# A change to a kernel

A Trainium2 kernel in Tile. Each change is traced through the code before it is run; then its result is given, and at the end why.

## The inputs

From the reference program:

~~~python
D_MODEL = 2048
BATCH = 1
SEQ = 512
DEPTH = 1
HEAD_DIM = 128
N_HEADS_A = 8
N_HEADS_B = 8
D_A = N_HEADS_A * HEAD_DIM
D_B = N_HEADS_B * HEAD_DIM
D_MIX = D_A + D_B
Q_RANK = 512
IDX_HEADS = 16
IDX_DIM = 64
TOPK_MAX = 256
N_BUCKETS = 32
MAX_DISTANCE = 128
Q_BLOCK = 128
N_GROUPS = 4
EXPERTS_PER_GROUP = 8
N_EXPERTS = N_GROUPS * EXPERTS_PER_GROUP
EXPERT_TOPK = 2
D_EXPERT = 512
MOE_BLOCK = 128
N_MOD = 6
EPS = 1e-6
IN_COLS = (Q_RANK, HEAD_DIM, HEAD_DIM, IDX_DIM, IDX_HEADS, D_B, D_B, D_B)
D_IN = sum(IN_COLS)
kernel_name = "hymba_dsa_stickbreak_hmoe_layer"
_drawn_inputs = setup_inputs
def setup_inputs(seed: int = 0) -> dict:
    key = jax.random.key(seed)
    ks = jax.random.split(key, 24)
    f = jnp.float32
    nrm = lambda k, shape, s: jax.random.normal(k, shape, f) * s
    L, D = DEPTH, D_MODEL
    return {
        "x": nrm(ks[0], (BATCH, SEQ, D), 1.0),
        "c": nrm(ks[1], (BATCH, D), 1.0),
        "w_mod": nrm(ks[2], (L, D, N_MOD * D), 0.5 * D ** -0.5),
        "b_mod": nrm(ks[3], (L, N_MOD * D), 0.02),
        "ln1_g": 1.0 + nrm(ks[4], (L, D), 0.02),
        "w_in": nrm(ks[5], (L, D, D_IN), D ** -0.5),
        "q_norm_g": 1.0 + nrm(ks[6], (L, Q_RANK), 0.02),
        "w_q_up": nrm(ks[7], (L, Q_RANK, D_A + IDX_HEADS * IDX_DIM), Q_RANK ** -0.5),
        "q_gain": 1.0 + nrm(ks[8], (L, HEAD_DIM), 0.02),
        "k_gain": 1.0 + nrm(ks[9], (L, HEAD_DIM), 0.02),
        "rel_bias": nrm(ks[10], (N_BUCKETS, N_HEADS_A), 0.5),
        "gn_a": 1.0 + nrm(ks[11], (L, D_A), 0.02),
        "gn_b": 1.0 + nrm(ks[12], (L, D_B), 0.02),
        "w_out": nrm(ks[13], (L, D_MIX, D), D_MIX ** -0.5),
        "ln2_g": 1.0 + nrm(ks[14], (L, D), 0.02),
        "router_g": nrm(ks[15], (L, D, N_GROUPS), D ** -0.5),
        "router_e": nrm(ks[16], (L, D, N_EXPERTS), D ** -0.5),
        "w_gate": nrm(ks[17], (L, N_EXPERTS, D, D_EXPERT), D ** -0.5),
        "w_up": nrm(ks[18], (L, N_EXPERTS, D, D_EXPERT), D ** -0.5),
        "w_down": nrm(ks[19], (L, N_EXPERTS, D_EXPERT, D), D_EXPERT ** -0.5),
    }
def setup_inputs(seed=0):
    import zlib
    import numpy as np
    out = dict(_drawn_inputs(seed))
    spreads = {}
    factors = {'ln1_g': 4.006,
     'q_norm_g': 4.74,
     'q_gain': 8.0,
     'k_gain': 8.0,
     'gn_a': 8.0,
     'gn_b': 7.873,
     'ln2_g': 4.507}
    for name, (base, spread) in spreads.items():
        noise = np.random.default_rng([zlib.crc32(name.encode()), seed]).standard_normal(out[name].shape)
        drawn = base * np.exp(spread * noise) if base else spread * noise
        out[name] = __import__('jax').numpy.asarray(drawn.astype(out[name].dtype))
    for name, factor in factors.items():
        out[name] = (out[name] * factor).astype(out[name].dtype)
    return out
~~~

## The kernel

This version passes the check below. Parts that the changes do not touch are left out, as marked.

~~~python
import math
from contextlib import ExitStack
import numpy as np
import concourse.bass as bass
import concourse.tile as tile
from concourse import mybir
from concourse.bass import ds
from concourse._compat import with_exitstack
F32 = mybir.dt.float32
F32R = mybir.dt.float32r
BF = mybir.dt.bfloat16
I32 = mybir.dt.int32
AF = mybir.ActivationFunctionType
OP = mybir.AluOpType
AX = mybir.AxisListType
PSUM = bass.MemoryType.PSUM
P = 128
S = 512
D = 2048
HD = 128
NA = 848
NE = 32
EPS = 1e-6
NEG = -1e30
SEL = -3e38
CAP = 64
# ... lines 27 to 34 stand in the diff
RATES = (1.2, 1.4, 1.1, 1.5, 0.6, 0.95, 0.2, 0.8, 0.65)
# ... lines 36 to 42 stand in the diff
    def __init__(self, n):
        self.q, self.owed, self.k = [[] for _ in range(n)], 0.0, 0
    def add(self, lane, *gs):
        self.q[lane] += gs
    def tick(self, n=1.0):
        self.owed += n * len(self.q)
        while self.owed >= 1:
            self.owed -= 1
            q = self.q[self.k]
            self.k = (self.k + 1) % len(self.q)
            if q and next(q[0], StopIteration) is StopIteration:
# ... lines 54 to 60 left out
def tile_hybrid_layer(ctx: ExitStack, tc, A, out, dbg=None):
    nc = tc.nc
    x, xT, w_mod, w_in, w_q_up, rel_bias, w_out = (
        A[k] for k in ("x", "xT", "w_mod", "w_in", "w_q_up", "rel_bias", "w_out"))
    w_gate, w_up, w_down = A["w_gate"], A["w_up"], A["w_down"]
    sm = ctx.enter_context(tc.tile_pool(name="sm", bufs=1))
    big = ctx.enter_context(tc.tile_pool(name="big", bufs=23))
    ps = ctx.enter_context(tc.tile_pool(name="ps", bufs=4, space=PSUM))
    ctx.enter_context(tc.manual_schedule())
    def slot(shape, dt=F32, name="b"):
        t = big.tile(shape, dt, name=name, tag="b")
        return t
    def bank(tag, name, dt=F32):
        t = ps.tile([P, 512], dt, name=name, tag=tag)
        return t
    V, G, T, SC, Q = nc.vector, nc.gpsimd, nc.tensor, nc.scalar, nc.sync
    def act(o, i, f=AF.Copy, **kw):
        return SC.activation(o, i, f, **kw)
    def mm(o, l, r, start, stop, skip=False):
        return T.matmul(o, l, r, start=start, stop=stop, skip_group_check=skip)
    def debug(name, ap):
        if dbg is not None and name in dbg:
            G.dma_start(dbg[name], ap)
    def k2(shape, name, dt=F32):
        t = sm.tile(shape, dt, name=name, tag="k2", bufs=4)
        return t
    vecs = sm.tile([P, NV], F32, name="vecs")
    cst = sm.tile([P, NC_], F32, name="cst")
    ohd = k2([32, 384], "ohd")
    relb = sm.tile([32, 8], F32, name="relb")
    Q.dma_start(vecs, A["vecs"])
    xt = []
    def load_x(c):
        t = slot([P, 4, S], name=f"xt{c}")
# ... lines 95 to 97 left out
    G.dma_start(cst, A["cst"])
    G.dma_start(ohd, A["ohd"])
    G.dma_start(relb, rel_bias)
    ident = cst[:, C_ID:C_ID + 128]
# ... lines 102 to 105 left out
    ones, mones = (t.to_broadcast([P, P]) for t in (one1, mone1))
# ... lines 107 to 109 left out
    cmask = cst[:, C_CM:C_CM + 128]
    ustrict = cst[:, C_US:C_US + 128]
# ... lines 112 to 116 left out
    V.tensor_scalar(sil, sil, 1.0, None, op0=OP.add)
    V.reciprocal(sil, sil)
    V.tensor_tensor(sil, sil, vecs[:, V_C:V_C + 16], op=OP.mult)
    def rstd(o, i, n):
        act(o, i, AF.Ln, scale=1.0 / n, bias=eps)
        act(o, o, AF.Exp, scale=-0.5)
        t = sm.tile(list(o.shape), F32, name="rt", tag="tmp", bufs=3)
        V.scalar_tensor_tensor(t, i, n * EPS, o, op0=OP.add, op1=OP.mult)
        V.scalar_tensor_tensor(t, t, 1.0 / n, o, op0=OP.mult, op1=OP.mult)
        V.tensor_scalar(t, t, -0.5, 1.5, op0=OP.mult, op1=OP.add)
        V.tensor_tensor(o, o, t, op=OP.mult)
# ... lines 128 to 138 left out
    def src(it):
        k = it[0]
        if k == "m":
            _, v, c, q = it
            if c is None:
                return w_mod_v[:, q, v * D:v * D + D], [P, D]
            o, n, r = PIECES[c]
            return w_mod_v[:, r * q:r * q + r, v * D + o:v * D + o + n], [P, r, n]
        if k == "A":
            _, c, h = it
            return w_in_v[c][:, h, :, 0:NA], [P, 2, NA]
        if k == "B":
            _, n, c = it
# ... lines 152 to 154 left out
        if k == "O":
            _, c, q = it
# ... lines 157 to 161 left out
        if it[1] >= NE - 2:
            return w_dc_v[it[1]][..., 512 * it[2]:512 * it[2] + 512], [P, 4, 512]
        return w_d_v[it[1], it[2]], [P, D]
    PIECES = tuple((256 * d, 256, 8) for d in range(8))
    items = []
    def halves(w):
        return [w] if w[0] == "A" else [w + (0,), w + (1,)]
    for d, (o, n, r) in enumerate(PIECES):
        mod = [("m", v, d, q) for v in (SH1, SC1) for q in range(16 // r)]
        es = [(o // 512, o % 512 // 256 + e) for e in range(n // 256)]
        wa, wb = ([k + e for e in es] for k in (("A",), ("B", 2)))
# ... lines 173 to 177 left out
    def spread(ws, n):
        ws = [p for w in ws for p in halves(w)]
        for k, w in enumerate(ws):
            items.append(w)
            for _ in range(n * (k + 1) // len(ws) - n * k // len(ws)):
# ... lines 183 to 185 left out
    work.update({f"O{k}": [("O", c, q) for q in range(a, b)] for k, (c, a, b) in enumerate(OSEG)})
# ... lines 187 to 189 left out
    n_phase1 = len(items)
    for n in range(NE // 2):
        items += [(k, 2 * n + r, c) for k in "gud" for c in range(4) for r in range(2)]
    raw, begun, n_loaded = {}, set(), 0
    def load_to(n):
        nonlocal n_loaded
        while n_loaded < min(n, len(items)):
            it = items[n_loaded]
            n_loaded += 1
            if it[0] in "BQO":
                it = it[:-1]
                if it in begun:
                    continue
                begun.add(it)
            ap, shape = src(it)
            t = slot(shape, name="w_" + "_".join(map(str, it)))
            if it[0] == "B":
                for e in range(2):
                    Q.dma_start(t[:, e], ap[:, e])
            else:
                Q.dma_start(t, ap)
            raw[it] = t
# ... lines 212 to 220 left out
    def gemv(acc, w, s, cut, first):
        lo, hi = slice(0, cut), slice(cut, acc.shape[-1])
        if first:
            V.tensor_scalar(acc[:, lo], w[:, lo], s, None, op0=OP.mult)
            act(acc[:, hi], w[:, hi], AF.Identity, scale=s)
        else:
            V.scalar_tensor_tensor(acc[:, lo], w[:, lo], s, acc[:, lo], op0=OP.mult, op1=OP.add)
            act(w[:, hi], w[:, hi], AF.Identity, scale=s)
            G.tensor_tensor(acc[:, hi], acc[:, hi], w[:, hi], op=OP.add)
    def mod_chunk(v, c, q, lag):
        w = raw.pop(("m", v, c, q))
        if c is None:
            if q == 0:
                accs[v] = slot([P, D], name=f"accv{v}")
                if v in (G1, G2):
                    G.memset(accs[v], 0.0)
                    G.dma_start(accs[v][0:1], A["b_gate"][int(v == G2):int(v == G2) + 1])
# ... lines 238 to 243 left out
        if q == 0:
            accs[v, c] = k2([P, n], f"acc{v}{c}") if v == SH1 and c else bank("at", f"md{v}{c}")
        acc = accs[v, c]
        for i in range(r):
            s = sil[:, r * q + i:r * q + i + 1]
            if v == SC1 or c == 0:
                k = 32 * (i % 4)
                mm(acc[k:k + 32, :n], s.to_broadcast([P, 32]), w[:, i], q == 0 and i < 4, r * q + i >= 12, True)
            else:
                gemv(acc, w[:, i], s, n * SHARE // 16, q == 0 and i == 0)
    def first_cols(c):
        o, n, _ = PIECES[c]
        return n // 256, slice(o // 128, (o + n) // 128)
    def turned(v, c):
        pb = accs.pop((v, c))
        e, k = first_cols(c)
        row = sm.tile([P, 256 * e], F32, name="row", tag="tmp", bufs=3)
        act(row, pb[:, :256 * e])
        yield
        for m in range(e):
            for j in range(2):
                T.transpose(pb[:, 256 * m + 128 * j:256 * m + 128 * j + 128],
                            row[:, 256 * m:256 * m + 256].rearrange("r (p j) -> r j p", j=2)[:, j], ident)
        dst, bo = ((sh1, V_SH1), (a1, V_SC1))[v == SC1]
        V.tensor_reduce(dst[:, k], pb[:, :256 * e].rearrange("p (j i r) -> p j r i", i=4, r=32)[:, :, 0], axis=AX.X, op=OP.add)
        V.tensor_tensor(dst[:, k], dst[:, k], vecs[:, bo + k.start:bo + k.stop], op=OP.add)
        if v == SC1:
            V.scalar_tensor_tensor(a1[:, k], a1[:, k], 1.0, vecs[:, V_LN1 + k.start:V_LN1 + k.stop],
                                   op0=OP.add, op1=OP.mult)
    def sh1_done(c):
        pb, acc = bank("at", f"sh1{c}"), accs.pop((SH1, c))
        e, k = first_cols(c)
        l = acc.rearrange("p (m q j) -> p m j q", m=e, j=2)
        for m in range(e):
            for j in range(2):
                for q in range(4):
                    qs = slice(32 * q, 32 * q + 32)
                    mm(pb[qs, 2 * m + j:2 * m + j + 1], l[:, m, j, qs], one1, True, True)
        V.tensor_tensor(sh1[:, k], pb[:, :2 * e], vecs[:, V_SH1 + k.start:V_SH1 + k.stop], op=OP.add)
    def mod_done(v, c, acc):
        pb = bank("at", f"md{v}{c}")
        if v in (G1, G2):
            mm(pb, ones, acc, True, True)
            act(acc, pb)
            rowv[v] = accs[v]
            return
        l = acc.rearrange("p (q j) -> p j q", j=4)
        for j in range(4):
            for q in range(4):
                qs = slice(32 * q, 32 * q + 32)
                mm(pb[qs, j:j + 1], l[:, j, qs], one1, True, True)
        cs = slice(4 * c, 4 * c + 4)
        bo, dst = {SC2: (V_SC2, a2), SH2: (V_SH2, sh2)}[v]
        V.tensor_tensor(dst[:, cs], pb[:, :4], vecs[:, bo + 4 * c:bo + 4 * c + 4], op=OP.add)
        if v == SC2:
            V.scalar_tensor_tensor(dst[:, cs], dst[:, cs], 1.0, vecs[:, V_LN2 + 4 * c:V_LN2 + 4 * c + 4],
                                   op0=OP.add, op1=OP.mult)
    hH, hL = [], []
    def split(src_t, shape, name):
        h, l = slot(shape, F32R, name=name + "H"), slot(shape, F32R, name=name + "L")
        act(h, src_t)
        V.tensor_tensor(l, src_t, h.bitcast(F32), op=OP.subtract)
        return h, l
    def make_h(c, j):
        if j == 0:
            hH.append(slot([P, 4, S], F32R, name=f"h{c}H"))
            hL.append(slot([P, 4, S], F32R, name=f"h{c}L"))
# ... lines 311 to 319 left out
    def w_chunk(it):
        if it[0] == "A":
# ... lines 322 to 325 left out
        t = slot([P, 2, 2, 512], F32R, name="hl")
# ... lines 327 to 332 left out
    def advance(it, lag):
        nonlocal n_done
        target = it if isinstance(it, int) else items.index(it)
        while n_done <= target:
            load_to(n_done + 1 + AHEAD)
# ... lines 338 to 343 left out
        load_to(n_done + AHEAD)
    rb = sm.tile([P, S], F32, name="rb", tag="rb", bufs=2)
    pss = bank("at", "xss")
# ... lines 347 to 349 left out
    load_to(6)
    for c in range(4):
        sq = slot([P, 4, S], name=f"xsq{c}")
        act(sq, xt[c], AF.Square)
        sr = sm.tile([P, S], F32, name="sqr", tag="tmp", bufs=3)
        V.tensor_reduce(sr, sq.rearrange("p j t -> p t j"), axis=AX.X, op=OP.add)
        mm(pss, ones, sr, c == 0, c == 3)
    rstd(rb, pss, D)
    def times_rb(c, js, eng):
        for j in js:
            eng.tensor_tensor(xt[c][:, j], xt[c][:, j], rb, op=OP.mult)
    times_rb(0, range(2), V)
    for c in (2, 3):
        times_rb(c, range(4), G)
    pb = bank("at", "b31")
    mm(pb[:8, :384], relb, ohd, True, True)
    brow = k2([8, 384], "brow")
# ... lines 367 to 369 left out
    V.tensor_copy(identb, ident)
    V.tensor_scalar(smaskb, ustrict, -NEG, NEG, op0=OP.mult, op1=OP.add)
    V.tensor_scalar(negU, ustrict, -1.0, None, op0=OP.add)
    dram = ctx.enter_context(tc.tile_pool(name="dram", bufs=1, space=bass.MemoryType.DRAM))
    bd = dram.tile([8, 384], F32, name="bd")
    G.dma_start(bd, brow)
    tb = []
    def make_tb():
        hank = slot([P, 8, 256], name="hank")
        G.dma_start(hank, bass.AP(tensor=bd.tensor, offset=bd.offset, ap=[[1, P], [384, 8], [1, 256]]))
# ... lines 380 to 404 left out
    def piece(d):
        o, n, _ = PIECES[d]
# ... lines 407 to 409 left out
        A, B = ({e: HL.pop(k + (e,)) for e in es} for k in (("A", c), ("B", 2, c)))
        first, last = d == 0, d == len(PIECES) - 1
# ... lines 412 to 423 left out
        pb = bank("at", "ka")
# ... lines 425 to 477 left out
    for _ in prepare(0):
# ... lines 479 to 483 left out
        for _ in piece(d):
            next(nxt, None)
        for _ in nxt:
# ... lines 487 to 492 left out
    def chain_a():
        pc = bank("at", "cqss")
# ... lines 495 to 522 left out
        V.scalar_tensor_tensor(kp, kp, kq, rk, op0=OP.mult, op1=OP.mult)
# ... lines 524 to 537 left out
    def main_b(n, c, h):
        wH, wL = HL.pop(("B", n, c, h))
        if c == 0 and h == 0:
            mbanks["b"] = [bank("mm", f"B{n}{i}") for i in range(4)]
        pm = mbanks["b"]
        for i in range(4):
            for jj in range(2):
                j = 2 * h + jj
                first, last = c == 0 and j == 0, c == 3 and j == 3
                a, b = hH[c][:, j], hL[c][:, j]
                s = slice(128 * i, 128 * i + 128)
                if n < 4:
                    mm(pm[i], wH[:, jj, s], a, first, False)
                    mm(pm[i], wH[:, jj, s], b, False, False)
                    mm(pm[i], wL[:, jj, s], a, False, last)
                else:
                    mm(pm[i], a[:, s], wH[:, jj], first, False)
                    mm(pm[i], a[:, s], wL[:, jj], False, False)
                    mm(pm[i], b[:, s], wH[:, jj], False, last)
            if c == 3 and h == 1:
                lst = (qb, kb, vb)[n // 2]
                if i == 0:
                    lst[n % 2] = slot([P, 4, S], name=f"B{n}")
# ... lines 561 to 567 left out
    def main_q(n, h):
        wH, wL = HL.pop(("Q", n, h))
        if h == 0:
            mbanks["b"] = [bank("mm", f"Q{n}{i}") for i in range(4)]
        pm = mbanks["b"]
        for i in range(4):
            for jj in range(2):
                j = 2 * h + jj
                a, b = cqH[0][:, j], cqL[0][:, j]
                s = slice(128 * i, 128 * i + 128)
# ... lines 578 to 580 left out
            if h == 1:
                lst = qi if n >= 2 else qa
                if i == 0:
                    lst[n % 2] = slot([P, 4, S], name=f"Q{n}")
# ... lines 585 to 588 left out
    def q_norm(n):
        pq = bank("at", "qss")
        for i in range(4):
            sq = sm.tile([P, S], F32, name="qsq", tag="tmp", bufs=3)
# ... lines 593 to 602 left out
    def index(i):
        W = 128 * (i + 1)
        sel[i] = acc = k2([P, W], f"sel{i}")
        G.memset(acc[:, :W - 128], 0.0)
        G.tensor_copy(acc[:, W - 128:], cmask)
        for hh in range(16):
            pb = bank("at", "ix")
            r = slice(64 * (hh % 2), 64 * (hh % 2) + 64)
            mm(pb[:, :W], qi[hh // 8][r, (hh // 2) % 4, 128 * i:128 * i + 128], kidx[r, :W], True, True)
            yield
            rt = sm.tile([P, S], F32, name="rt", tag="tmp", bufs=3)
            act(rt[:, :W], pb[:, :W], AF.Relu, scale=absw[:, i, hh:hh + 1])
            V.scalar_tensor_tensor(acc, rt[:, :W], sgnw[:, i, hh:hh + 1], acc, op0=OP.mult, op1=OP.add)
        debug(f"score{i}", acc)
        indexed[i] = True
        yield
    def topk(i):
# ... lines 620 to 622 left out
        acc = sel[i]
        for r in range(16):
            m8 = sm.tile([P, 8], F32, name="m8", tag="m8", bufs=2)
            V.max(out=m8, in_=acc)
            V.match_replace(out=acc, in_to_replace=m8, in_values=acc, imm_value=SEL)
            yield
        V.tensor_scalar(acc, acc, SEL, NEG, op0=OP.not_equal, op1=OP.mult)
        selected[i] = True
        yield
    def dsa(i, hp):
        W = 128 * (i + 1)
        ts = slice(128 * i, 128 * i + 128)
# ... lines 635 to 637 left out
        both = slot([P, 2, 2, S], name="lg")
        lg, pT = both[:, 0], both[:, 1].rearrange("p a b -> p (a b)").rearrange("p (b n) -> p b n", b=4)
        nm = sm.tile([P, 6], F32, name="nm", tag="nm", bufs=2)
        mk = cmask if i == 0 else sel[i]
        for hh in range(2):
            pb = bank("at", "lgp")
            mm(pb[:, :W], qa[g][:, h0 + hh, ts], kp[:, :W], True, True)
            yield
            V.scalar_tensor_tensor(lg[:, hh, :W], pb[:, :W], rq[:, g, h0 + hh, i:i + 1], mk,
                                   op0=OP.mult, op1=OP.add)
# ... lines 648 to 651 left out
        V.reduce_max(out=nm[:, 0:2], in_=lg[:, :, :W], axis=AX.X, negate=True)
        yield
        for hh in range(2):
            act(lg[:, hh, :W], lg[:, hh, :W], AF.Exp, bias=nm[:, hh:hh + 1], accum_out=nm[:, 2 + hh:3 + hh])
# ... lines 656 to 660 left out
        for b in range(0, i + 1, 2):
            n = min(2, i + 1 - b)
            pb = bank("at", "pTp")
            for k in range(n):
                for hh in range(2):
                    T.transpose(pb[:, 256 * k + 128 * hh:256 * k + 128 * hh + 128],
                                lg[:, hh, 128 * (b + k):128 * (b + k) + 128], ident)
# ... lines 668 to 670 left out
        po = bank("at", "po")
        for b in range(i + 1):
            mm(po[:, :256], nat[:, b, 0:128], pT[:, b], b == 0, b == i)
        yield
        act(qa[g][:, h0:h0 + 2, ts], po[:, :256].rearrange("p (h t) -> p h t", h=2))
# ... lines 676 to 678 left out
    pk = [slice(o, o + 512 - 128 * j) for j, o in enumerate((0, 512, 896, 1152))]
    todo, weighed = list(range(8)), []
    def stick(h):
# ... lines 682 to 684 left out
        buf = slot([P, 1664], name="st")
        tot = buf[:, 1152:1664]
        for js in ((2, 3), (1,), (0,)):
            o = pk[js[0]].start
            at = {j: slice(pk[j].start - o, pk[j].stop - o) for j in js}
            n = at[js[-1]].stop
            z = bank("at", "z")[:, :n]
            for j in js:
                zj = z[:, at[j]]
# ... lines 694 to 703 left out
            if js == (2, 3):
                mm(z[:, 128:256], mones, e[:, 256:384], False, False, True)
                G.tensor_tensor(tot[:, 384:], e[:, 128:256], e[:, 256:384], op=OP.add)
            else:
                mm(z[:, 128:], mones, tot[:, 128 * js[0] + 128:], False, False, True)
            for j in js:
                mm(z[:, at[j]], negU, e[:, at[j]], False, j == js[-1], True)
            if js == (1,):
                G.tensor_tensor(tot[:, 256:], tot[:, 256:], e[:, 128:], op=OP.add)
            if js[0]:
                G.tensor_copy(tot[:, 128 * js[0]:128 * js[0] + 128], e[:, 0:128])
# ... lines 715 to 718 left out
    def stick_pv(h, buf):
        g, hh = divmod(h, 4)
        po = bank("at", "pob")
        for j in (3, 2, 1, 0):
            mm(po[:, 128 * j:], vb[g][:, j, 128 * hh:128 * hh + 128], buf[:, pk[j]], j == 3, j == 0, True)
        yield
        act(qb[g][:, hh], po)
        if ssb[g] is None:
            ssb[g] = k2([P, S], f"ssb{g}")
            act(ssb[g], po, AF.Square)
        else:
            t = sm.tile([P, S], F32, name="sqt", tag="tmp", bufs=3)
            act(t, po, AF.Square)
            G.tensor_tensor(ssb[g], ssb[g], t, op=OP.add)
# ... lines 733 to 738 left out
    def sticks(left=0):
        while stick_left[0] > left:
            if weighed and vb_done[weighed[0][0] // 4]:
                yield from stick_pv(*weighed.pop(0))
            elif len(todo) > left and opened[0] < room() and kb_done[todo[0] // 4] and qb_done[todo[0] // 4]:
                yield from stick(todo.pop(0))
# ... lines 745 to 748 left out
    def norm_o(n, o, gn):
        while (dsa_left, stick_left)[n][0]:
            yield
        if n == 0:
            ss = [k2([P, S], "ssa")]
            act(ss[0], o[0][:, 0], AF.Square)
            for h in range(1, 8):
                sq = sm.tile([P, S], F32, name="osq", tag="tmp", bufs=3)
                act(sq, o[h // 4][:, h % 4], AF.Square)
                G.tensor_tensor(ss[0], ss[0], sq, op=OP.add)
# ... lines 759 to 763 left out
        pb = bank("at", f"on{n}")
        for g, sq in enumerate(ss):
            mm(pb, ones, sq, g == 0, g == len(ss) - 1)
        r = sm.tile([P, S], F32, name=f"ro{n}", tag="rb", bufs=2)
# ... lines 768 to 770 left out
        for g in range(2):
            while not h_left[0] <= 2:
                yield
            h, l = (slot([P, 4, S], F32R, name=f"o{n}{g}{z}") for z in "HL")
            for hh in range(5):
                if hh < 4:
                    k = gn + 4 * g + hh
                    V.scalar_tensor_tensor(o[g][:, hh], o[g][:, hh], vecs[:, k:k + 1], r, op0=OP.mult, op1=OP.mult)
# ... lines 779 to 792 left out
    def steps(name, rate):
        for it in (it for it in main if it[0] + str(it[1]) == name):
# ... lines 795 to 798 left out
            for _ in (main_b if it[0] == "B" else main_q)(*it[1:]):
# ... lines 800 to 810 left out
    low_eng[0] = G
# ... lines 812 to 824 left out
    x1 = []
    ssx = sm.tile([P, 4, 4], F32, name="ssx")
    Rs = slot([P, 2, 16, 36], name="router")
    R0, R3 = Rs[:, 0], Rs[:, 1]
    G.dma_start(R0, A["router"].rearrange("p (j n) -> p j n", j=16))
    rowb = sm.tile([P, 36], F32, name="rowb")
    rt = [None]
    def router_b():
        pb = bank("at", "rowb")
        for j in range(16):
            mm(pb[:, :36], sh2[:, j:j + 1].to_broadcast([P, P]), R0[:, j], j == 0, j == 15)
        V.tensor_copy(rowb, pb[:, :36])
    def router_w():
        V.tensor_tensor(R3, R0, a2[:, :, None].to_broadcast([P, 16, 36]), op=OP.mult)
        rt[0] = bank("at", "router")
    def main_o(c, q, h, start, stop):
        wH, wL = HL.pop(("O", c, q, h))
        if start:
            mbanks["b"] = [bank("mm", f"O{c}{i}") for i in range(4)]
        if q == 0 and h == 0:
            xc = slot([P, 4, 512], name=f"x1_{c}")
            Q.dma_start(xc, x_v[:, :, 512 * c:512 * c + 512])
            x1.append(xc)
        pm = mbanks["b"]
        oH, oL = oS[q // 2, q % 2]
        for t in range(4):
            ts = slice(128 * t, 128 * t + 128)
            for jj in range(2):
                j = 2 * h + jj
                first, last = start and jj == 0, stop and jj == 1
                mm(pm[t], oH[:, j, ts], wH[:, jj], first, False)
                mm(pm[t], oH[:, j, ts], wL[:, jj], False, False)
                mm(pm[t], oL[:, j, ts], wH[:, jj], False, last)
            if (c, q, h) == (3, 3, 1):
                add_up(c, t, pm, V)
                if t:
                    turn(c, t - 1)
                if t > 1:
                    route(c, t - 2)
            yield
        if stop:
            if c == 3:
                turn(c, 3)
                route(c, 2)
# ... lines 869 to 880 stand in the diff
    def add_up(c, t, pm, eng):
# ... lines 882 to 887 stand in the diff
            T.transpose(pt[:, 128 * j:128 * j + 128], x1[c][:, t].rearrange("p (k j) -> p j k", j=4)[:, j], ident)
        x1T[t] = sm.tile([P, S], F32, name="x1T", tag="rb", bufs=2)
        act(x1T[t], pt)
        jk = sm.tile([P, S], F32, name="jk", tag="tmp", bufs=3)
        act(jk, x1[c][:, t], AF.Square, accum_out=ssx[:, t, c:c + 1])
    def route(c, t):
        for j in range(4):
            mm(rt[0][:, 36 * t:36 * t + 36], x1T[t][:, 128 * j:128 * j + 128], R3[:, 4 * c + j],
               c == 0 and t == 0 and j == 0, c == 3 and t == 3 and j == 3, True)
    def resid(c):
# ... lines 898 to 907 left out
        debug(f"x1_{c}", x1[c])
    seg_of = {("O", c, q, h): k for k, (c, a, b) in enumerate(OSEG) for q in range(a, b) for h in range(2)}
# ... lines 910 to 912 left out
    for k, it in enumerate(main_os):
        if it == ("O", 0, 2, 0):
            lanes.until(lambda: (1, 1) in oS)
        if k == len(main_os) - 1:
            advance(n_phase1 - 1, 1)
            lanes.drain()
        advance(main_os[min(k + 1, len(main_os) - 1)], LAG)
        for _ in main_o(*it[1:], it in starts, it in ends):
            lanes.tick(RATES[5 + min(seg_of[it], 3)])
# ... lines 922 to 928 stand in the diff
    V.tensor_tensor(lgt, rt[0][:, :144].rearrange("p (t e) -> p t e", t=4), r2[:, :, None].to_broadcast([P, 4, 36]),
                    op=OP.mult)
    V.tensor_tensor(lgt, lgt, rowb[:, None, :].to_broadcast([P, 4, 36]), op=OP.add)
    debug("lgt", lgt)
    gl, le = lgt[:, :, 0:4], lgt[:, :, 4:36].rearrange("p t (g e) -> p t g e", g=4)
    scratch, used = k2([P, 512], "scratch"), [0]
    def part(shape):
        n, o = math.prod(shape[1:]), used[0]
        used[0] += n
        v = scratch[:, o:o + n]
        return v if len(shape) == 2 else v.rearrange("p (a b) -> p a b", a=shape[1])
    def bc(v, n):
        return v[:, :, None].to_broadcast([P, 4, n])
    def exps(o, i, m, n, name):
        z = part([P, 4])
        V.tensor_tensor(o, i, bc(m, n), op=OP.subtract)
        act(o, o, AF.Exp)
        V.tensor_reduce(z, o, axis=AX.X, op=OP.add)
        V.reciprocal(z, z)
        return z
    def first_max(oh, m, i, order, n, name):
        V.reduce_max(out=m, in_=i, axis=AX.X)
        V.tensor_tensor(oh, i, bc(m, n), op=OP.is_equal)
        V.tensor_tensor(oh, oh, order[:, None, :].to_broadcast([P, 4, n]), op=OP.mult)
# ... lines 953 to 967 stand in the diff
    tmp = sm.tile([P, 4, 4, 8], F32, name="lsel", tag="tmp", bufs=3)
    V.tensor_tensor(tmp, le, ohg[:, :, :, None].to_broadcast([P, 4, 4, 8]), op=OP.mult)
    l8, p8 = part([P, 4, 8]), part([P, 4, 8])
    V.tensor_reduce(l8, tmp.rearrange("p t g e -> p t e g"), axis=AX.X, op=OP.add)
    oh1, oh2, m1, m2 = part([P, 4, 8]), part([P, 4, 8]), part([P, 4]), part([P, 4])
    first_max(oh1, m1, l8, d8, 8, "fm1")
    V.scalar_tensor_tensor(p8, oh1, NEG, l8, op0=OP.mult, op1=OP.add)
    first_max(oh2, m2, p8, d8, 8, "fm2")
    M = k2([P, 3, 4, 32], "M")
    for i, oh in enumerate((oh1, oh2)):
        V.tensor_tensor(M[:, i].rearrange("p t (g e) -> p t g e", g=4),
                        ohg[:, :, :, None].to_broadcast([P, 4, 4, 8]),
                        oh[:, :, None, :].to_broadcast([P, 4, 4, 8]), op=OP.mult)
    V.tensor_tensor(M[:, 2], M[:, 0], M[:, 1], op=OP.add)
    pp = bank("at", "pos")
    mm(pp[:, :128], ustrict, M[:, 2].rearrange("p t e -> p (t e)"), True, False, True)
    for u in range(4):
        mm(pp[:, 32 * u + 32:160], ones, M[:, 2, u:u + 1].to_broadcast([P, 4 - u, 32]), False, u == 3, True)
    while deferred:
        later_run()
    posE = sm.tile([P, 4, 32], F32, name="posE", tag="tmp", bufs=3)
    V.tensor_tensor(posE, pp[:, :128].rearrange("p (t e) -> p t e", t=4),
                    cst[:, None, C_EI:C_EI + 32].to_broadcast([P, 4, 32]), op=OP.add)
    key = st([P, 2, 4], "key")
    for i in range(2):
# ... lines 993 to 1002 stand in the diff
    V.tensor_reduce(p2, p8, axis=AX.X, op=OP.add)
    V.tensor_tensor(p2, p2, z8, op=OP.mult)
    den = part([P, 4])
    V.tensor_tensor(den, z8, p2, op=OP.add)
    V.reciprocal(den, den)
    V.tensor_tensor(den, den, zg, op=OP.mult)
    V.tensor_tensor(gt[:, 0], z8, den, op=OP.mult)
# ... lines 1010 to 1072 stand in the diff
    base = n_phase1
    def need(i, k, e, c):
        load_to(base + i + 1 + AH)
        return raw.pop((k, e, c))
# ... lines 1077 to 1087 stand in the diff
        for f in range(4):
            T.transpose(pt[:, 128 * f:128 * f + 128], u[:, 128 * f:128 * f + 128], ident)
        uT = k2([P, S], "uT")
        act(uT, pt)
        return uT
    def down(py, uT, f, ws):
# ... lines 1094 to 1161 stand in the diff
    for b in range(1, 4):
        V.scalar_tensor_tensor(nbk, cnt, float(CAP + 128 * b), nbk, op0=OP.is_gt, op1=OP.add)
    tot = st([P, 1], "tot")
    toti = sm.tile([P, 1], I32, name="toti")
    V.tensor_reduce(tot, nbk, axis=AX.X, op=OP.add)
    V.tensor_copy(toti, tot)
    reg = nc.values_load(toti[0:1, 0:1], min_val=0, max_val=16,
                         skip_runtime_bounds_check_because="1024 assignments fill under 16 such blocks")
# ... lines 1170 to 1178 stand in the diff
        for i in range(5):
            k, a, b = 1 << i, end[:, i % 2], end[:, (i + 1) % 2]
            V.tensor_copy(b[:, :k], a[:, :k])
            V.tensor_tensor(b[:, k:], a[:, k:], a[:, :32 - k], op=OP.add)
        end = end[:, 1]
        num = ov[:, 257:258]
        V.memset(num, 0.0)
        with tc.For_i(0, reg, 1):
            oc = ov[:, 264:272]
            ei = sm.tile([P, 1], I32, name="ei")
            V.tensor_scalar(j32, end, num, None, op0=OP.is_le)
            V.tensor_reduce(oc[:, 0:1], j32, axis=AX.X, op=OP.add)
            V.tensor_copy(ei, oc[:, 0:1])
            V.tensor_scalar(oc[:, 1:2], oc[:, 0:1], 512.0, None, op0=OP.mult)
            V.tensor_scalar(ohe, cst[:, C_EI:C_EI + 32], oc[:, 1:2], None, op0=OP.is_equal)
            V.tensor_tensor(j32, end, nbk, op=OP.subtract)
            V.tensor_tensor(j32, j32, ohe, op=OP.mult)
            V.tensor_reduce(oc[:, 2:3], j32, axis=AX.X, op=OP.add)
            V.tensor_tensor(oc[:, 3:4], num, oc[:, 2:3], op=OP.subtract)
            V.tensor_scalar(oc[:, 3:4], oc[:, 3:4], 128.0, float(CAP), op0=OP.mult, op1=OP.add)
            V.tensor_tensor(oc[:, 3:4], oc[:, 3:4], oc[:, 1:2], op=OP.add)
# ... lines 1200 to 1209 stand in the diff
                    w = slot([P, 4, 512], name="wo")
# ... lines 1211 to 1230 stand in the diff
_CST = None
def _constants():
    p = np.arange(128)
    cst = np.zeros((128, NC_), np.float32)
    cst[:, C_ID:C_ID + 128] = np.eye(128)
# ... lines 1236 to 1242 stand in the diff
    cst[:, C_D4:C_D4 + 4] = np.arange(4, 0, -1)[None, :]
    flip = (p[:, None] + p[None, :] == 127).astype(np.float32)
    d = 255 - np.arange(384)
    dd = np.maximum(d, 1).astype(np.float32)
    large = 16 + (np.log(dd / np.float32(16)) / np.float32(math.log(8)) * 16).astype(np.int32)
    b = np.where(d < 16, d, np.minimum(large, 31))
    ohd = ((b[None, :] == np.arange(32)[:, None]) & (d >= 0)[None, :]).astype(np.float32)
    return cst, ohd, flip
def _prepare(inputs):
    f = lambda n: np.asarray(inputs[n])
    fold = lambda v: v.reshape(4, 128, 4, -1).transpose(1, 0, 2, 3).reshape(128, -1)
    fold8 = lambda v: v.reshape(8, 128, 2).transpose(1, 0, 2).reshape(128, -1)
    tall = lambda v: v.reshape(-1, 128).T
    bm = f("b_mod").reshape(6, 2048)
    vecs = np.concatenate(
        [fold8(bm[1]), fold8(bm[0]), fold(bm[4]), fold(bm[3]), fold8(f("ln1_g")), fold(f("ln2_g")),
         f("c").reshape(128, 16), tall(f("q_norm_g")), tall(f("q_gain")), tall(f("k_gain")), tall(f("gn_a")),
         tall(f("gn_b"))], axis=1)
    cst, ohd, flip = _constants()
    a = {
        "x": f("x").reshape(512, 2048), "xT": f("x").reshape(512, 2048).T, "w_mod": f("w_mod")[0],
# ... lines 1264 to 1269 stand in the diff
    import concourse.bacc as bacc
    from concourse.bass_utils import run_bass_kernel_spmd
    arrays = _prepare(inputs)
    nc = bacc.Bacc("TRN2", target_bir_lowering=False, num_devices=1)
    aps = {n: nc.dram_tensor(f"in_{n}", a.shape, mybir.dt.from_np(a.dtype), kind="ExternalInput").ap()
           for n, a in arrays.items()}
    o = nc.dram_tensor("out_0_dram", (512, 2048), F32, kind="ExternalOutput").ap()
    with tile.TileContext(nc) as tc:
        tile_hybrid_layer(tc, aps, o)
    r = run_bass_kernel_spmd(nc, [{f"in_{n}": a for n, a in arrays.items()}], core_ids=[0])
    return r.results[0]["out_0_dram"].reshape(1, 512, 2048)
~~~

## The check

Each version is built for the chip and then run in the instruction-level simulator with its race detector on. The run must end, and the outputs must be finite and agree with the reference within bounds. A version can fail by a data race, a semaphore race, a deadlock, NaN or inf, wrong values, a read of memory that it has not written, or a refusal by the build. The simulator fills memory that was never written with NaN and refuses most reads of bytes that still belong to an earlier tile. Tile gives a tile its slot at its first write; tiles of one tag take their slots in the order in which the code first writes them, while other ready work may be reordered; a deadlock over slots is found when the kernel is built.

## Change 1, to the kernel above

~~~diff
--- before.py
+++ after.py
@@ -27,8 +27,9 @@
 V_SC1, V_SH1, V_SC2, V_SH2, V_LN1, V_LN2, V_C = (16 * i for i in range(7))
 V_QN, V_QG, V_KG, V_GA, V_GB = 112, 116, 117, 118, 126
 NV = 134
-C_ID, C_US, C_CM, C_IO, C_SK, C_EI, C_D8, C_D4 = 0, 128, 256, 384, 512, 528, 560, 568
-NC_ = 572
+C_ID, C_US, C_CM, C_SK, C_EI, C_D8, C_D4 = 0, 128, 256, 384, 400, 432, 440
+NC_ = 444
+AWAY = 4096
 ORDER = ("B0", "B4", "Q2", "Q3", "Q0", "Q1", "B1", "B3", "B5")
 SEGS = ("B0 B4 Q2 Q3", "Q0 Q1 B1", "B3", "B5", "O0 O1", "O2 O3 O4 O5")
 MODS = (5, 7, 4, 11, 4, 30)
@@ -36,7 +37,6 @@
 ROOM = (3, 3, 4)
 PRE = 3
 FAR = ("B0",)
-GATH = (6, 2)
 SHARE = 6
 CUT = (1280, 1280, 1536, 768)
 class Lanes:
@@ -869,12 +869,14 @@
                 route(c, 3)
                 V.tensor_reduce(rs, ssx, axis=AX.X, op=OP.add)
                 rstd(r2, rs, D)
+                keep(c)
             while len(deferred) > (2 if c == 3 else 0):
                 later_run()
             if c < 3:
                 for t in range(4):
                     add_up(c, t, pm, G)
                 if q == 3:
+                    keep(c)
                     lanes.add(0, resid(c))
     r2, rs = (sm.tile([P, 4], F32, name=n) for n in ("r2", "rs"))
     x1T = {}
@@ -882,6 +884,9 @@
         tmp = sm.tile([P, S], F32, name="mix", tag="tmp", bufs=3)
         V.tensor_tensor(tmp, pm[t], rowv[G1][:, 512 * c:512 * c + 512], op=OP.mult)
         eng.tensor_tensor(x1[c][:, t], x1[c][:, t], tmp, op=OP.add)
+    x1d = dram.tile([S, D], F32, name="x1d")
+    def keep(c):
+        G.dma_start(x1d.rearrange("(t p) d -> p t d", p=P)[:, :, 512 * c:512 * c + 512], x1[c])
     def turn(c, t):
         pt = bank("at", "x1t")
         for j in range(4):
@@ -922,7 +927,7 @@
         if k < len(main_os) - 1:
             later_run()
     lanes.drain()
-    load_to(n_phase1 + 15)
+    load_to(n_phase1 + 11)
     def st(shape, name):
         return sm.tile(shape, F32, name=name)
     lgt = k2([P, 4, 36], "lgt")
@@ -953,15 +958,7 @@
         w = part([P, 4])
         V.reduce_max(out=w, in_=oh, axis=AX.X)
         V.tensor_tensor(oh, oh, bc(w, n), op=OP.is_equal)
-    iota, slotk = cst[:, C_IO:C_IO + 128], cst[:, C_SK:C_SK + 16]
-    def prep(kbase, iota=iota):
-        oh_t = sm.tile([P, 4, P], F32, name="oht", tag="tmp", bufs=3)
-        V.scalar_tensor_tensor(oh_, iota[:, None, :].to_broadcast([P, 4, P]), kbase,
-                               bc(key[:, 0], P), op0=OP.add, op1=OP.is_equal)
-        V.scalar_tensor_tensor(oh_t, iota[:, None, :].to_broadcast([P, 4, P]), kbase,
-                               bc(key[:, 1], P), op0=OP.add, op1=OP.is_equal)
-        V.tensor_tensor(oh_, oh_, oh_t, op=OP.add)
-        V.tensor_tensor(oh_, oh_, bc(r2, P), op=OP.mult)
+    slotk = cst[:, C_SK:C_SK + 16]
     pg, ohg, mg = part([P, 4, 4]), part([P, 4, 4]), part([P, 4])
     d4, d8 = cst[:, C_D4:C_D4 + 4], cst[:, C_D8:C_D8 + 8]
     first_max(ohg, mg, gl, d4, 4, "fmg")
@@ -993,10 +990,20 @@
         kt = sm.tile([P, 4, 32], F32, name="kt", tag="tmp", bufs=3)
         V.tensor_tensor(kt, M[:, i], posE, op=OP.mult)
         V.tensor_reduce(key[:, i], kt, axis=AX.X, op=OP.add)
-    oh_ = k2([P, 4, P], "ohp")
-    prep(0.0)
     cnt = st([P, 32], "cnt")
     V.tensor_copy(cnt, pp[:, 128:160])
+    rows = slot([P, 4, S], name="rows")
+    more = slot([P, 2, S], name="more")
+    rrow, toki = more[:, 0], more[:, 1]
+    G.dma_start(toki, A["toki"])
+    def make_row(dst, col):
+        pb = bank("at", "rows")
+        for t in range(4):
+            mm(pb[:, 128 * t:128 * t + 128], col[:, t:t + 1].to_broadcast([P, P]), ident, True, True)
+        act(dst, pb)
+    make_row(rows[:, 0], key[:, 0])
+    make_row(rows[:, 1], key[:, 1])
+    make_row(rrow, r2)
     zg, gt = exps(pg, gl, mg, 4, "zg"), st([P, 2, 4], "gt")
     z8, p2 = exps(p8, l8, m1, 8, "z8"), part([P, 4])
     V.tensor_tensor(p8, p8, oh2, op=OP.mult)
@@ -1010,63 +1017,66 @@
     V.tensor_tensor(gt[:, 1], p2, den, op=OP.mult)
     debug("key", key)
     debug("gt", gt)
-    rows = slot([P, 4, S], name="rows")
-    def make_rows():
-        for i, col in enumerate((key[:, 0], key[:, 1], gt[:, 0], gt[:, 1])):
-            pb = bank("at", "rows")
-            for t in range(4):
-                mm(pb[:, 128 * t:128 * t + 128], col[:, t:t + 1].to_broadcast([P, P]), ident, True, True)
-            act(rows[:, i], pb)
-    def prep_t(sk):
+    xg = [slot([P, D], name=f"xg{i}") for i in range(2)]
+    for t in xg:
+        G.memset(t, 0.0)
+    def find(sk, xs):
         oT = k2([P, S], "oT", F32R)
-        g = sm.tile([P, 4], F32, name="gs", tag="gs", bufs=2)
+        g = sm.tile([P, 6], F32, name="gs", tag="gs", bufs=3)
+        gi = sm.tile([P, 1], I32, name="gi", tag="gi", bufs=3)
         t1 = sm.tile([P, S], F32, name="t1", tag="tmp", bufs=3)
         V.tensor_scalar(t1, rows[:, 0], sk, None, op0=OP.is_equal)
         V.scalar_tensor_tensor(oT, rows[:, 1], sk, t1, op0=OP.is_equal, op1=OP.add)
+        t2 = sm.tile([P, S], F32, name="t2", tag="tmp", bufs=3)
+        V.scalar_tensor_tensor(t2, oT.bitcast(F32), 1.0, toki, op0=OP.mult, op1=OP.mult, accum_out=g[:, 0:1])
+        V.tensor_scalar(g[:, 1:2], g[:, 0:1], float(AWAY), None, op0=OP.add)
+        V.tensor_copy(gi, g[:, 1:2])
+        G.indirect_dma_start(xs, None, x1d[:, :], bass.IndirectOffsetOnAxis(ap=gi[:, 0:1], axis=0),
+                             bounds_check=S - 1, oob_is_err=False)
+        t3 = sm.tile([P, S], F32, name="t3", tag="tmp", bufs=3)
+        V.scalar_tensor_tensor(t3, oT.bitcast(F32), 1.0, rrow, op0=OP.mult, op1=OP.mult, accum_out=g[:, 2:3])
+        return oT, g
+    def gates(sk, g):
         for i in range(2):
             t2 = sm.tile([P, S], F32, name="t2", tag="tmp", bufs=3)
             V.scalar_tensor_tensor(t2, rows[:, i], sk, rows[:, 2 + i], op0=OP.is_equal, op1=OP.mult,
-                                   accum_out=g[:, i:i + 1])
-        V.tensor_tensor(g[:, 2:3], g[:, 0:1], g[:, 1:2], op=OP.add)
-        return oT, g[:, 2:3]
-    def gather(xe, c):
+                                   accum_out=g[:, 3 + i:4 + i])
+        V.tensor_tensor(g[:, 5:6], g[:, 3:4], g[:, 4:5], op=OP.add)
+        return g[:, 5:6]
+    def normed(xs, g, cs=slice(0, D)):
+        V.tensor_scalar(xs[:, cs], xs[:, cs], g[:, 2:3], None, op0=OP.mult)
+    def turn_x(xe, xs, c):
         pb = bank("at", "ga")
-        for t in range(4):
-            for j in range(4):
-                mm(pb[:, 128 * j:128 * j + 128], x1[c][:, t].rearrange("p (k j) -> p j k", j=4)[:, j], oh_[:, t],
-                   t == 0 and j == 0, t == 3 and j == 3, True)
-            yield
+        for j in range(4):
+            T.transpose(pb[:, 128 * j:128 * j + 128],
+                        xs[:, 512 * c:512 * c + 512].rearrange("p (k j) -> p j k", j=4)[:, j], ident)
         for j in range(4):
             k = 4 * c + j
             act(xe[:, k], pb[:, 128 * j:128 * j + 128], AF.Identity, bias=sh2[:, k:k + 1], scale=a2[:, k:k + 1])
-    acc = [None] * 4
-    state = {"first": True}
+    acc = x1
     def gated(y, g, yH, yL, q):
         cs = slice(512 * q, 512 * q + 512)
         yt = sm.tile([P, S], F32, name="yt", tag="tmp", bufs=3)
         V.scalar_tensor_tensor(yt, y, g, rowv[G2][:, cs], op0=OP.mult, op1=OP.mult)
         act(yH[:, cs], yt)
         V.tensor_tensor(yL[:, cs], yt, yH[:, cs].bitcast(F32), op=OP.subtract)
-    def combine(oT, yH, yL, q, t, first):
-        pb = bank("at", "cb")
+    def combine(oT, yH, yL, q, t, tag="at"):
+        pb = bank(tag, "cb")
         cs = slice(512 * q, 512 * q + 512)
         ts = slice(128 * t, 128 * t + 128)
         mm(pb, oT[:, ts], yH[:, cs], True, False)
         mm(pb, oT[:, ts], yL[:, cs], False, True)
-        V.tensor_tensor(acc[q][:, t], pb, (x1 if first else acc)[q][:, t], op=OP.add)
-    def gather_pair(n):
-        xe = slot([P, 16, P], name="xe")
-        yield xe
-        for c in range(4):
-            yield from gather(xe, c)
-    def finish_pair(n, oT, yH, yL):
-        if n == 0:
-            for q in range(4):
-                acc[q] = slot([P, 4, 512], name=f"acc{q}")
+        return lambda: V.tensor_tensor(acc[q][:, t], pb, acc[q][:, t], op=OP.add)
+    def add_pair(oT, yH, yL):
+        for q in range(4):
+            for f in [combine(oT, yH, yL, q, t, "mm") for t in range(4)]:
+                f()
+            yield
+    def last_pair(oT, yH, yL):
         for q in range(4):
             for t in range(4):
-                combine(oT, yH, yL, q, t, n == 0)
-                if n == NE // 2 - 1 and t % 2:
+                combine(oT, yH, yL, q, t)()
+                if t % 2:
                     Q.dma_start(out_v[:, t - 1:t + 1, 512 * q:512 * q + 512], acc[q][:, t - 1:t + 1])
                 yield
     AH = 9
@@ -1077,11 +1087,13 @@
     def flat(g):
         for _ in g:
             pass
-    def hidden(pgu):
+    def gate_fn(pb):
         sg = sm.tile([P, S], F32, name="sg", tag="rb", bufs=2)
-        act(sg, pgu[0], AF.Silu)
+        act(sg, pb, AF.Silu)
+        return sg
+    def hidden(sg, pb):
         u = sm.tile([P, S], F32, name="u", tag="rb", bufs=2)
-        V.tensor_tensor(u, sg, pgu[1], op=OP.mult)
+        V.tensor_tensor(u, sg, pb, op=OP.mult)
         return u
     def hidden_t(u):
         pt = bank("at", "uT")
@@ -1094,68 +1106,70 @@
         for r in range(2):
             hs = slice(64 * r, 64 * r + 64)
             mm(py[hs], uT[:, 128 * f + 64 * r:128 * f + 64 * r + 64], ws[r], f == 0, f == 3, True)
-    gp = gather_pair(0)
-    xe = next(gp)
+    xe = slot([P, 16, P], name="xe")
+    oT, g = find(slotk[:, 0:1], xg[0])
+    make_row(rows[:, 2], gt[:, 0])
+    make_row(rows[:, 3], gt[:, 1])
+    for c in range(4):
+        normed(xg[0], g, slice(512 * c, 512 * c + 512))
+        turn_x(xe, xg[0], c)
     done = iter(())
-    for n in range(NE // 2):
+    NP = NE // 2
+    for n in range(NP):
         pgu = []
         i = 24 * n
+        last = n == NP - 1
         for k in "gu":
-            if k == "u" and n + 1 < NE // 2:
-                prep(1024.0 * (n + 1))
             po = bank("at", k)
             pgu.append(po)
+            if k == "g":
+                gate = gates(slotk[:, n:n + 1], g)
+                if not last:
+                    after = find(slotk[:, n + 1:n + 2], xg[(n + 1) % 2])
             for c in range(4):
                 ws = [need(i + r, k, 2 * n + r, c) for r in range(2)]
                 i += 2
-                if n == 0 and k == "g":
-                    for _ in range(5 if c == 0 else 4):
-                        next(gp, None)
-                if n == 0 and k == "u" and c == 1:
-                    make_rows()
                 for j in range(4):
                     for r in range(2):
                         hs = slice(64 * r, 64 * r + 64)
                         mm(po[hs], xe[:, 4 * c + j, hs], ws[r][:, j], c == 0 and j == 0, c == 3 and j == 3, True)
-                    if j % 2:
-                        next(done, None)
+                if (k, c) in (("g", 2), ("u", 1)):
+                    next(done, None)
+            if k == "g":
+                sg = gate_fn(po)
+        u = hidden(sg, pgu[1])
+        next(done, None)
+        uT = hidden_t(u)
+        next(done, None)
         flat(done)
-        u = hidden(pgu)
-        gp = iter(())
-        if n + 1 < NE // 2:
-            gp = gather_pair(n + 1)
-            xe = next(gp)
-        for _ in range(GATH[0]):
-            next(gp, None)
-        uT = hidden_t(u)
-        for _ in range(GATH[1]):
-            next(gp, None)
-        oT, g = prep_t(slotk[:, n:n + 1])
+        if not last:
+            normed(xg[(n + 1) % 2], after[1])
+            xe = slot([P, 16, P], name="xe")
         py = [bank("mm", f"y{q}") for q in range(4)]
-        last = n == NE // 2 - 1
         if last:
             yH, yL = slot([P, D], F32R, name="yH"), slot([P, D], F32R, name="yL")
-            done = finish_pair(n, oT, yH, yL)
+            done = last_pair(oT, yH, yL)
         for f in range(4):
             ws = [need(i + r, "d", 2 * n + r, f) for r in range(2)]
             i += 2
             if last:
                 for k in range(4):
                     down(py[f], uT, k, [w[:, k] for w in ws])
-                gated(py[f], g, yH, yL, f)
+                gated(py[f], gate, yH, yL, f)
                 for _ in range(4 if f else 0):
                     next(done)
                 continue
             for q in range(4):
                 down(py[q], uT, f, [w[:, 512 * q:512 * q + 512] for w in ws])
-                next(gp, None)
+                if q % 2 and f < 2:
+                    turn_x(xe, xg[(n + 1) % 2], 2 * f + q // 2)
         if last:
             break
-        flat(gp)
         yH, yL = slot([P, D], F32R, name="yH"), slot([P, D], F32R, name="yL")
         for q in range(4):
-            gated(py[q], g, yH, yL, q)
-        done = finish_pair(n, oT, yH, yL)
+            gated(py[q], gate, yH, yL, q)
+        done = add_pair(oT, yH, yL)
+        oT, g = after
     flat(done)
     nbk = st([P, 32], "nbk")
     V.tensor_scalar(nbk, cnt, float(CAP), None, op0=OP.is_gt)
@@ -1170,9 +1184,7 @@
     with tc.If(reg > 0):
         ov = k2([P, 512], "ov")
         end = ov[:, 0:64].rearrange("p (i e) -> p i e", i=2)
-        j32, ohe, ip, pc = ov[:, 64:96], ov[:, 96:128], ov[:, 128:256], ov[:, 256:257]
-        V.tensor_copy(ip[:, 0:64], iota[:, 0:64])
-        V.tensor_scalar(ip[:, 64:], iota[:, 0:64], 64.0, None, op0=OP.add)
+        j32, ohe, pc = ov[:, 64:96], ov[:, 96:128], ov[:, 256:257]
         V.tensor_scalar(pc, slotk[:, 0:1], 512.0, -448.0, op0=OP.is_ge, op1=OP.mult)
         V.tensor_tensor(pc, pc, slotk[:, 0:1], op=OP.add)
         V.tensor_copy(end[:, 0], nbk)
@@ -1200,10 +1212,12 @@
             V.tensor_tensor(oc[:, 4:5], oc[:, 3:4], pc, op=OP.add)
             er = nc.values_load(ei[0:1, 0:1], engines=[mybir.EngineType.SP], min_val=0, max_val=NE - 1,
                                 skip_runtime_bounds_check_because="a count of experts that end before a block")
-            prep(oc[:, 3:4], ip)
+            oT, g = find(oc[:, 4:5], xg[0])
+            g = (g, gates(oc[:, 4:5], g))
+            normed(xg[0], g[0])
             xo = slot([P, 16, P], name="xo")
             for c in range(4):
-                flat(gather(xo, c))
+                turn_x(xo, xg[0], c)
             pgu = [bank("at", f"go{i}") for i in range(2)]
             for pk, wv in zip(pgu, (w_g_v, w_u_v)):
                 for c in range(4):
@@ -1211,20 +1225,19 @@
                     Q.dma_start(w, wv[ds(er, 1), c].rearrange("a p j f -> p (a j) f"))
                     for j in range(4):
                         mm(pk, xo[:, 4 * c + j], w[:, j], c == 0 and j == 0, c == 3 and j == 3)
-            uT = hidden_t(hidden(pgu))
+            uT = hidden_t(hidden(gate_fn(pgu[0]), pgu[1]))
             py = [bank("mm", f"yo{i}") for i in range(4)]
             for f in range(4):
                 w = slot([P, D], name="wo")
                 Q.dma_start(w, w_d_v[ds(er, 1), f].rearrange("a p d -> p (a d)"))
                 for q in range(4):
                     mm(py[q], uT[:, 128 * f:128 * f + 128], w[:, 512 * q:512 * q + 512], f == 0, f == 3)
-            oT, g = prep_t(oc[:, 4:5])
             yH, yL = slot([P, D], F32R, name="yH"), slot([P, D], F32R, name="yL")
             for q in range(4):
-                gated(py[q], g, yH, yL, q)
+                gated(py[q], g[1], yH, yL, q)
             for q in range(4):
                 for t in range(4):
-                    combine(oT, yH, yL, q, t, False)
+                    combine(oT, yH, yL, q, t)()
             V.tensor_scalar(num, num, 1.0, None, op0=OP.add)
         for q in range(4):
             Q.dma_start(out_v[:, :, 512 * q:512 * q + 512], acc[q])
@@ -1236,7 +1249,6 @@
     cst[:, C_CM:C_CM + 128] = np.where(p[None, :] > p[:, None], NEG, 0.0)
     cst[:, C_US:C_US + 128] = (p[:, None] < p[None, :])
     key = (p // 64) * 512 + p % 64
-    cst[:, C_IO:C_IO + 128] = key[None, :]
     cst[:, C_SK:C_SK + 16] = key[:, None] + 1024 * np.arange(16)[None, :]
     cst[:, C_EI:C_EI + 32] = 512 * np.arange(32)[None, :]
     cst[:, C_D8:C_D8 + 8] = np.arange(8, 0, -1)[None, :]
@@ -1264,6 +1276,7 @@
         "w_in": f("w_in")[0], "w_q_up": f("w_q_up")[0], "rel_bias": f("rel_bias"),
         "w_out": f("w_out")[0], "w_gate": f("w_gate")[0], "w_up": f("w_up")[0], "w_down": f("w_down")[0],
         "router": fold(np.concatenate([f("router_g")[0], f("router_e")[0]], axis=1)), "vecs": vecs, "b_gate": bm[[2, 5]], "cst": cst, "ohd": ohd, "flip": flip,
+        "toki": np.tile(np.arange(512, dtype=np.float32) - AWAY, (128, 1)),
     }
     return {k: np.ascontiguousarray(v) for k, v in a.items()}
 def kernel(**inputs):
~~~

### Trace

1. The hunks in order.
 - Constants: `C_IO` goes, `NC_ = 444`, `AWAY = 4096`.
 - `GATH` removed.
 - `main_o`: `keep(c)` added at c == 3 and at c < 3, q == 3.
 - `x1d`, a DRAM tile [512, 2048], and `keep`, a gpsimd DMA.
 - `load_to(n_phase1 + 11)` instead of 15.
 - `prep`, `iota`, `oh_` removed.
 - `rows`, `more` (`rrow`, `toki`) in pool `big`; `make_row` uses "at" banks.
 - `xg` (two `big` slots); `find`, `gates`, `normed`, `turn_x`; tags "gs" (3 buffers, 6 columns), "gi", "tmp", "k2".
 - `acc = x1`; `combine` returns a closure; `add_pair` uses "mm" banks, `last_pair` "at".
 - `hidden` split in two; pair loop reordered.
 - Overflow loop: `find(oc[:, 4:5], xg[0])`.
 - Host: `C_IO` column removed, `toki` input added.

2. Constants. `C_SK` 384 takes 16 columns to 400, `C_EI` takes 32 to 432, `C_D8` 8 to 440, `C_D4` 4 to 444 = `NC_`. Printed uses of `C_IO`, `iota`, `ip`, `GATH` and `oh_` are all removed. Lines left out might use them, but nothing printed shows it.

3. Is `x1d` written in full, from final data? Column block c comes from `x1[c]`, where `x1[c][:, t]` holds tokens 128t..128t+127. The view `"(t p) d -> p t d"` matches. For c < 3, `keep(c)` follows four `add_up` calls under `q == 3`, the last segment of that c. For c == 3, `add_up(c, t, pm, V)` ran for t = 0..3 at (3,3,1) before the `stop` block. `x1d` is created in the body before `main_o` is called. All four blocks precede the first `find`. The Trainium skill's DMA page says one queue does not order a read after a write; completion must be waited for. `x1d` is a Tile tile, named in both instructions (`x1d.rearrange(...)` and `x1d[:, :]`), so Tile makes that wait.

4. Index arithmetic. `toki[p, j] = j - 4096`. With one match at token j, `g[:, 0:1]` is j − 4096 and `g[:, 1:2]` is j. With no match the sum is 0 and the index is 4096. `bounds_check=S - 1` with `oob_is_err=False` skips that row. All values are exact in fp32, and `V.tensor_copy(gi, ...)` makes them int32. `make_row` gives out[m, n] = col[n], placed at 128t + n, which is the token number; `rows` and `rrow` use the same order.

5. Do skipped rows hold NaN or unwritten bytes? `G.memset(t, 0.0)` fills both `xg` tiles, each [P, 2048] fp32, before any `find`. Later a skipped row holds an earlier pair's finite row, scaled in place. `g[:, 2:3]` is the sum of `oT * rrow`, 0 with no match, so `normed` makes the row 0. `xe` for that slot is then `sh2`, its gate is 0, and its `oT` row is 0, so nothing is added. This closes on the memset and the zero scale.

6. Layout in `turn_x`. The transposed view takes column 512c + 4k + j into partition k, chunk 4c + j: the layout that `turn` uses and `a2`, `sh2` are indexed by. Each of four transposes fills a 128-column piece of one "at" bank; all are complete writes. Partition p of `xg` is slot p, `slotk[:, n]` = (p // 64)·512 + p % 64 + 1024n, so slots 0–63 serve expert 2n and 64–127 expert 2n+1, matching `hs` in the matmuls.

7. First reads of `rows[:, 2:4]`. `find` reads only rows 0 and 1, `toki`, `rrow`. `gates` reads rows 2 and 3; its first call is in the loop, after both `make_row(rows[:, 2], ...)` and `make_row(rows[:, 3], ...)`. `gt` is finished by then.

8. Pool `big`, 23 slots. Fixed in the pair loop: `x1` 4, `rowv[G2]` 1, `rows` 1, `more` 1, `xg` 2 = 9. Before n = 0: 11 weights and `xe` give 21. Trip n = 0, c = 0: `need(1)` loads to 11, nothing new. c = 1: `need(2)`, `need(3)` load items 11 and 12, reaching 23 even with items 0 and 1 unreleased. At f = 3, items 22..32 are 11, plus 9, plus the next `xe`: 21; then `yH`, `yL` make 23. At n = 1, c = 0, items 33 and 34 take the slots of 22 and 23, whose last readers are earlier `down` matmuls. The next `xe` is first written in the down phase after `flat(done)` has spent the old `yH`, `yL`. Is there a circular wait? Each wait is on instructions written earlier, so none is found.

9. Tag "k2", 4 buffers. In trip n at `uT`: `oT(n-1)` (still needed by `done`), `oT(n)`, `oT(n+1)`, `uT(n)`: exactly 4. `uT(n-1)` ended with the previous down phase and `oT(n-2)` with the previous `flat(done)`. At n = 0, `scratch`, `lgt` and `M` have had their last uses before the loop. In the overflow branch `ov`, `oT`, `uT` make 3. It fits, without spare.

10. Small tags. "gs": `g(n)` lives through trip n beside `g(n+1)`, two of three. "tmp": `t1` ends at `oT`, and `t2`, `t3` end at their own instructions. "rb": `sg` and `u`, two of two; the next `sg` waits on the previous product.

11. PSUM. `add_pair` uses four "mm" banks per q; its four adds are written before the next q's matmuls. The old `py` banks are released by `gated` before that. Calls to `next(done, None)` come at (g,2), (u,1), after `u` and after `uT`: q = 0..3, and `flat(done)` ends it before the new `py` is written. In `combine` the closure binds its own `pb`, `q`, `t`, so late binding does not occur. "at" holds `po` for g and u, then `uT` and `ga` in turn; four suffice. For the last pair, f = 1..3 advance `done` 4 steps each, 12 of 16, and the final `flat` does the rest; each q is after `gated` of that q.

12. `acc = x1`. Does any later read need unaltered x1? The old `gather` is gone; gathers now read `x1d`. `keep` reads `x1` before the first add, and that write-after-read is tracked. Lines 898–907 of `resid` are left out; the old gather also used `x1` as `resid` left it, and the printed use there is a debug read.

13. Operand legality. `G` touches SBUF and DRAM only: memset, DMA and indirect DMA; the skill's DMA page gives indirect transfers to GPSIMD. PSUM operands go to ACT, V and PE. `oT.bitcast(F32)` feeds V; `accum_out` goes to fp32 columns. `x1d[:, :]` is a full view of the tile; whether the builder restricts the source of an indirect DMA further is not shown. SBUF use falls: `cst` loses 128 columns (512 bytes a partition), while "gs" and "gi" add little.

14. Overflow loop. `oc[:, 4:5]` is 512e + 64 + 128b + p, since `pc` is p for both halves (512 + p − 64 − 448 = p). `find`, `gates`, `normed`, `turn_x` run in that order, and `g = (g, gates(...))` then passes `g[0]` and `g[1]` correctly. `xg[0]` was written earlier.

15. Weighing. No fault follows from the printed lines. The riskiest access is the indirect gather, which writes only some rows of `xg`; `G.memset(t, 0.0)` and the zero of `g[:, 2:3]` close it. What remains is a builder restriction on that instruction and the tight counts of "big" and "k2". The forecast is a pass.

Verdict before the run: it passes the check (chance of passing: 77 in 100).

### Result

The version passed the check.

## Why change 1 passed

A near version deadlocked:

~~~text
DeadlockException: Deadlock detected!
Tile xg1_6486 (needed by I-6488, InstMemset from kernel.py::1022) is waiting for a slot of tag 'b' of pool 'big' (bufs=23); all of that tag's slots are held by accv5_5690, more_6448, rows_6447, w_g_0_0_6231, w_g_0_1_6265, w_g_0_2_6375, w_g_0_3_6379, w_g_1_0_6260, w_g_1_1_6373, w_g_1_2_6377, w_g_1_3_6381, w_u_0_0_6383, w_u_0_1_6387, w_u_0_2_6391, w_u_0_3_6395, w_u_1_0_6385, w_u_1_1_6389, w_u_1_2_6393, x1_0_4792, x1_1_5004, x1_2_5541, x1_3_5961, xg0_6485.
If the tiles on a line above must be live at the same time, raise bufs= for their tag or give some of them another tag.
  line 1290, in kernel: with tile.TileContext(nc) as tc:
~~~

From that version to this one:

~~~diff
--- before.py
+++ after.py
@@ -928,5 +928,5 @@
             later_run()
     lanes.drain()
-    load_to(n_phase1 + 15)
+    load_to(n_phase1 + 11)
     def st(shape, name):
         return sm.tile(shape, F32, name=name)
~~~

The place that decides is tag "b" of pool `big`, 23 slots, between the router and the pair loop. The first writes of `rows`, `more`, both `xg` tiles and `xe` come after the prefetch, while the prefetched weights have their first readers only in the pair loop. Their slots therefore cannot come back before `G.memset(t, 0.0)` has been placed. The rule is that a tag's tiles take slots in the order of their first writes; it is given with the check, and the message shows the block.

The line that keeps it right is `load_to(n_phase1 + 11)`. Live then are four `x1` tiles, `accv5`, `rows`, `more` and 11 weights, 18 in all. Two `xg` make 20 and `xe` 21. In the loop, `AH = 9` lets `need` add items 11 and 12 at c = 1, which makes 23.

The near version differs only in `load_to(n_phase1 + 15)`. Its message lists eight `w_g` and seven `w_u` tiles, four `x1`, `accv5`, `more`, `rows` and `xg0`: 15 + 4 + 3 + 1 = 23. `xg1`, needed by I-6488, an `InstMemset`, finds no slot. The weights that hold 15 of them wait for matmuls that need `xe`, which comes later still. The build found this, so no program reached a chip.

The trace in hindsight. Step 8 decided it: 9 fixed tiles, 11 weights and `xe` give 21, then 23 in the first trip. The recount agrees, and the same sum with 15 weights is 25, which the near version's message bears out at 23 holders with `xg1` still waiting. Step 12 rested partly on the left-out lines of `resid`, and step 13 left open whether the builder accepts `x1d[:, :]` as the source of the indirect DMA. The pass settles both for the build and the simulator only. It also settles the doubt in step 9 about "k2" at exactly 4 buffers. The last step named the gather as riskiest, and "big" only among the tight counts.

To carry over. When a change adds long-lived tiles to a tag that also holds prefetched weights, count the slots at each new tile's first write, with every prefetched tile whose first reader is written later still held.
